# A change to a kernel

A Trainium2 kernel in Tile. Each change is traced through the code before it is run; then its result is given, and at the end why.

## The inputs

From the reference program:

~~~python
D_MODEL = 1024
BATCH = 1
SEQ = 512
DEPTH = 1
A_HEADS = 16
A_HEAD_DIM = 64
A_WIDTH = A_HEADS * A_HEAD_DIM
DILATED_PATTERNS = ((128, 1), (512, 4), (2048, 16))
N_BUCKETS = 32
MAX_EXACT = N_BUCKETS // 2
MAX_DISTANCE = 2048
M_HEADS = 4
M_WIDTH = 2 * D_MODEL
M_HEAD_DIM = M_WIDTH // M_HEADS
CONV_K = 4
QKV_BLOCK = 4
CHUNK = 64
EPS = 1e-6
N_IN = 4 * A_WIDTH + 3 * M_WIDTH + 2 * D_MODEL
SPLIT_POINTS = (A_WIDTH, 2 * A_WIDTH, 3 * A_WIDTH, 4 * A_WIDTH, 4 * A_WIDTH + M_WIDTH, 4 * A_WIDTH + 2 * M_WIDTH, 4 * A_WIDTH + 3 * M_WIDTH)
kernel_name = 'hybrid_dilated_attn_mlstm_gated'
_first_inputs = setup_inputs
_narrow_inputs = setup_inputs
~~~

The reference program's inputs, by name, type and shape:

~~~text
x: float32 [1, 512, 1024]
norm_in_g: float32 [1, 1024]
w_in: float32 [1, 1024, 12288]
gate_b: float32 [1, 2048]
conv_w: float32 [1, 4, 2048]
conv_b: float32 [1, 2048]
wq_m: float32 [1, 512, 4, 4]
wk_m: float32 [1, 512, 4, 4]
wv_m: float32 [1, 512, 4, 4]
w_if: float32 [1, 6144, 8]
b_if: float32 [1, 8]
head_norm_g: float32 [1, 2048]
skip_m: float32 [1, 2048]
w_pa: float32 [1, 1024, 1024]
w_pb: float32 [1, 2048, 1024]
w_out: float32 [1, 1024, 1024]
rel_bias: float32 [32, 16]
norm_out_g: float32 [1024]
~~~

## The kernel

This version passes the check below. Lines that stand in the diff are not repeated here, as marked.

~~~python
# ... lines 1 to 3 stand in the diff
import concourse.bass as bass
import concourse.tile as tile
from concourse import mybir
from concourse._compat import with_exitstack
F32 = mybir.dt.float32
F32R = mybir.dt.float32r
I32 = mybir.dt.int32
AF = mybir.ActivationFunctionType
OP = mybir.AluOpType
P = 128
T = 512
NT = T // P
D = 1024
NK = D // P
MW = 2048
NMT = MW // P
HEADS_A = 16
HEADS_M = 4
EPS = 1e-6
NEG = -1.0e30
# ... lines 24 to 54 stand in the diff
        PE.matmul(ps, ll, rh, start=False, stop=last)
    def rsqrt(v, n, name):
        y = small(name + "_y", n)
        t = small(name + "_t", n)
        V.tensor_scalar(y.bitcast(I32), v.bitcast(I32), -0.5, float(0x5F3759DF), op0=OP.mult, op1=OP.add)
        for _ in range(3):
            V.tensor_tensor(t, y, y, op=OP.mult)
            V.tensor_tensor(t, t, v, op=OP.mult)
            V.tensor_scalar(t, t, -0.5, 1.5, op0=OP.mult, op1=OP.add)
            V.tensor_tensor(y, y, t, op=OP.mult)
# ... lines 65 to 77 stand in the diff
        order += [a["win"][CZM + 4 * h + c] for c in range(4)]
        order += [a["wpb"][h, c] for c in range(4)]
    for p in range(HEADS_A // 2):
        if p % 2 == 0:
            order += [a["win"][CV + p], a["win"][CV + p + 1]]
        order += [a["win"][c + p] for c in (CQ, CK, CZA)]
    for d in range(NK):
        order += [a["win"][CG + d], a["win"][CG + NK + d]]
    order += [a["wpa"][d] for d in range(NK)]
# ... lines 87 to 96 stand in the diff
    def weights(ahead=NAHEAD):
        while len(ready) < min(len(order), used[0] + 1 + ahead):
            load_weights()
        used[0] += 1
# ... lines 101 to 107 stand in the diff
        V.tensor_scalar(ms, ss, 1.0 / D, EPS, op0=OP.mult, op1=OP.add)
        r = rsqrt(ms, 1, "rx")
        V.tensor_scalar(xin[t], xin[t], r, None, op0=OP.mult)
        xs.append(xin[t])
    xh, xl = [], []
    for k in range(NK):
        ps = sc_bank("xT")
        for t in range(NT):
            PE.transpose(ps[:, t * P:(t + 1) * P], xs[t][:, k * P:(k + 1) * P], ident)
        h = slot("xh", F32R)[:, :T]
        l = slot("xl", F32R)[:, :T]
        g = pc[:, PC_NG + k:PC_NG + k + 1]
        A.activation(h, ps, AF.Copy, scale=g)
        V.scalar_tensor_tensor(l, ps, g, h.bitcast(F32), op0=OP.mult, op1=OP.subtract)
        xh.append(h)
        xl.append(l)
    def proj_t(name):
        hi, lo = weights()
        ps = mm_bank(name)
        for k in range(NK):
            c = slice(k * P, (k + 1) * P)
            mm3(ps, hi[:, c], lo[:, c], xh[k], xl[k], k == 0, k == NK - 1)
        return ps
    def proj_n(name):
        hl = [weights(), weights(NAHEAD - 1)]
        for t in range(NT):
            ps = mm_bank(name)[:, :256]
            tt = slice(t * P, (t + 1) * P)
            for k in range(NK):
                hi, lo = hl[k // 4]
# ... lines 138 to 151 stand in the diff
        V.tensor_scalar(c, xm[:, 0:T], w(0), half[:, 64 + ct:65 + ct], op0=OP.mult, op1=OP.add)
        for j in range(1, 4):
            V.scalar_tensor_tensor(c, xm[:, j:j + T], w(j), c, op0=OP.mult, op1=OP.add)
        th = slot("cth")[:, :T]
        A.activation(th, c, AF.Tanh)
        V.scalar_tensor_tensor(c, th, 1.0, c, op0=OP.add, op1=OP.mult)
        return c
    def split(src, name, n=T):
        h = slot(name + "h", F32R)[:, :n]
        l = slot(name + "l", F32R)[:, :n]
        A.activation(h, src, AF.Copy)
        V.tensor_sub(l, src, h.bitcast(F32))
        return h, l
    ust = [[slot("ust", F32R)[:, :512].rearrange("p (c m) -> p c m", c=4) for _ in range(4)] for _ in range(2)]
    def fold_gates():
        for m in range(2):
            for q in range(4):
# ... lines 169 to 178 stand in the diff
            u = slot("usum")[:, :128].rearrange("p (c g) -> p c g", c=NMT)
            first = True
            for n in ns:
                for o in range(4):
                    if first:
                        V.tensor_copy(u, wrep[n][:, :, o, :])
                        first = False
                    else:
                        V.tensor_add(u, u, wrep[n][:, :, o, :])
            for q in range(4):
                for g in range(2):
                    src = u[:, 4 * q:4 * q + 4, 4 * g:4 * g + 4]
                    uh = ust[m][q][:, :, 32 * g:32 * g + 4]
                    V.tensor_copy(uh, src)
                    V.tensor_sub(ust[m][q][:, :, 64 + 32 * g:68 + 32 * g], src, uh.bitcast(F32))
    def block_mats(names, h):
# ... lines 195 to 201 stand in the diff
        bq, bk = block_mats(("bqt", "bkt"), h)
        ps = sc_bank("M")
        for c in range(4):
            cc = slice(c * P, (c + 1) * P)
            PE.matmul(ps[:, cc], bk[:, cc], bq[:, cc], start=True, stop=True)
        Mh, Ml = slot("Mh", F32R)[:, :512], slot("Ml", F32R)[:, :512]
        sc = 512.0 ** -0.5
# ... lines 209 to 216 stand in the diff
    for ct in range(NMT):
        h, c = divmod(ct, 4)
        ps = proj_t("xm")
        if c == 0:
            Mh, Ml = fold_qk(h)
            sps = [sc_bank("S") for _ in range(3)]
# ... lines 223 to 234 stand in the diff
        kh, kl = split(ps, "kp")
        mh, ml = split(m[:, 3:], "xm")
        if ct == 0:
            fold_gates()
        for i, (w, x) in enumerate(((1, mh), (1, ml), (0, ch), (0, cl))):
            PE.matmul(gps, ust[w][ct // 4][:, ct % 4, :], x, start=ct == 0 and i == 0,
                      stop=ct == NMT - 1 and i == 3)
        for j in range(NT):
            t0 = j * P
            q0 = min(t0, T - 256)
            b, o = ((0, 0), (1, 0), (2, 0), (2, 256))[j]
            ss = slice(t0, t0 + P)
            mm3(sps[b][:, o:o + T - q0], kh[:, ss], kl[:, ss], ch[:, q0:], cl[:, q0:], c == 0 and j < 3, c == 3 and j != 2)
        if c == 3:
            sr = wide("sraw")
            A.activation(sr[:, 0:512], sps[0], AF.Copy)
            A.activation(sr[:, 512:896], sps[1][:, :384], AF.Copy)
            A.activation(sr[:, 896:1152], sps[2][:, :256], AF.Copy)
            A.activation(sr[:, 1152:1280], sps[2][:, 384:], AF.Copy)
            sraw.append(sr)
    def row(name, dt=F32):
        return slot(name, dt)[:4, :T]
    s1, s2, li, f = row("s1"), row("s2"), row("li"), row("f")
    V.tensor_copy(s2, gps[96:100])
    V.tensor_add(f, gps[32:36], s2)
    V.tensor_scalar(f, f, bif[:, 1:2], None, op0=OP.add)
    V.tensor_copy(s1, gps[64:68])
    V.tensor_add(li, gps[0:4], s1)
    V.tensor_scalar(li, li, bif[:, 0:1], None, op0=OP.add)
    nab, ex, u1, lnu, d1, t1 = (row(n) for n in ("nab", "ex", "u1", "lnu", "d1", "t1"))
    V.scalar_tensor_tensor(nab, f, -1.0, f, op0=OP.mult, op1=OP.min)
    A.activation(ex, nab, AF.Exp)
    V.tensor_scalar(u1, ex, 1.0, None, op0=OP.add)
    A.activation(lnu, u1, AF.Ln)
    V.scalar_tensor_tensor(d1, u1, -1.0, ex, op0=OP.add, op1=OP.subtract)
    V.tensor_scalar(t1, ex, 0.5, -1.0, op0=OP.mult, op1=OP.add)
    V.tensor_mul(d1, d1, t1)
    V.tensor_add(lnu, lnu, d1)
    lf = row("lf")
    V.scalar_tensor_tensor(lf, f, 0.0, lnu, op0=OP.min, op1=OP.subtract)
    ones = row("ones")
    G.memset(ones, 1.0)
    bb, aa, AA, em = row("bb"), row("aa"), row("AA"), row("em")
    V.tensor_tensor_scan(bb, ones, lf, 0.0, op0=OP.mult, op1=OP.add)
    V.tensor_sub(aa, li, bb)
    V.tensor_tensor_scan(AA, aa, aa, 0.0, op0=OP.max, op1=OP.max)
    V.tensor_add(em, bb, AA)
    A.activation(em, em, AF.Exp, scale=-1.0)
    ps = sc_bank("aT")
    for t in range(NT):
# ... lines 285 to 298 stand in the diff
        th = [slot("tho")[:, :T] for _ in range(NT)]
        for c in range(2):
            for t, ps in proj_n("om"):
                A.activation(th[t][:, 256 * c:256 * c + 256], ps, AF.Tanh, scale=0.5)
        return th
    def silu2(ps, name):
        z = slot(name)[:, :T]
        A.activation(z, ps, AF.Tanh, scale=0.5)
        V.scalar_tensor_tensor(z, z, 1.0, ps, op0=OP.add, op1=OP.mult)
        return z
    def head(h):
        bv, = block_mats(("bv",), h)
        ps = sc_bank("Abc")
        PE.matmul(ps, sel[:, h, :], Ah, start=True, stop=False)
        PE.matmul(ps, sel[:, h, :], Al, start=False, stop=True)
        Abc = slot("Abc")[:, :T]
        A.activation(Abc, ps, AF.Copy)
        wh, wl = wide_t("Wh"), wide_t("Wl")
        sr = sraw[h]
        off = (0, 512, 896, 1152)
        for j in range(NT):
            t0 = j * P
            n = T - t0
            aj = aT[:, j, 0, h:h + 1]
            e = slot("E")[:, :n]
            V.scalar_tensor_tensor(e[:, :P], Abc[:, t0:t0 + P], aj, cmask, op0=OP.subtract, op1=OP.max)
            A.activation(e[:, :P], e[:, :P], AF.Exp, scale=-1.0)
            if n > P:
                A.activation(e[:, P:], Abc[:, t0 + P:], AF.Exp, scale=-1.0, bias=aj)
            oo = slice(off[j], off[j] + n)
            V.tensor_mul(e, sr[:, oo], e)
            A.activation(wh[:, oo], e, AF.Copy)
            V.tensor_sub(wl[:, oo], e, wh[:, oo].bitcast(F32))
# ... lines 332 to 338 stand in the diff
            ps = sc_bank("v")
            for c in range(4):
                cc = slice(c * P, (c + 1) * P)
                PE.matmul(ps[:, cc], xm[c][:, s * P:(s + 1) * P], bv[:, cc], start=True, stop=True)
            v1, v2 = slot("vh", F32R)[:, :514], slot("vl", F32R)[:, :514]
            G.memset(v1[:, 512:].bitcast(F32), 1.0)
            G.memset(v2[:, 512:].bitcast(F32), 0.0)
            A.activation(v1[:, :512], ps, AF.Copy)
            V.tensor_sub(v2[:, :512], ps, v1[:, :512].bitcast(F32))
            vh.append(v1)
            vl.append(v2)
        tho = gate_o(h)
        mv = small("mv", 8)
        rr = small("rr", 4)
        us = []
        for t in range(NT):
            pa = pv_bank("num")
            pb = pv_bank("num")
            for j in range(t + 1):
                tt = slice(off[j] + (t - j) * P, off[j] + (t - j + 1) * P)
                mm3(pa[:, :256], wh[:, tt], wl[:, tt], vh[j][:, :256], vl[j][:, :256], j == 0, j == t)
            for j in range(t + 1):
                tt = slice(off[j] + (t - j) * P, off[j] + (t - j + 1) * P)
                mm3(pb[:, :258], wh[:, tt], wl[:, tt], vh[j][:, 256:], vl[j][:, 256:], j == 0, j == t)
            u = tho[t]
            V.scalar_tensor_tensor(u[:, :256], tho[t][:, :256], 1.0, pa[:, :256], op0=OP.add, op1=OP.mult)
            V.scalar_tensor_tensor(u[:, 256:], tho[t][:, 256:], 1.0, pb[:, :256], op0=OP.add, op1=OP.mult)
            V.tensor_scalar(rr[:, t:t + 1], pb[:, 256:257], 2.0, None, op0=OP.mult)
            bs = small("bs", 6)
            V.bn_stats(bs, u)
            V.bn_aggr(mv[:, 2 * t:2 * t + 2], bs)
            us.append(u)
        V.scalar_tensor_tensor(rr, rr, -1.0, rr, op0=OP.mult, op1=OP.max)
        V.scalar_tensor_tensor(rr, aT[:, :, 1, h], 2.0, rr, op0=OP.mult, op1=OP.max)
        V.reciprocal(rr, rr)
        va = small("va", 4)
        V.tensor_mul(va, mv.rearrange("p (t w) -> p t w", w=2)[:, :, 1], rr)
        V.tensor_mul(va, va, rr)
        V.tensor_scalar(va, va, EPS, None, op0=OP.add)
        rs = rsqrt(va, 4, "rh")
        V.tensor_mul(rs, rs, rr)
        for t in range(NT):
            V.tensor_scalar(us[t], us[t], mv[:, 2 * t:2 * t + 1], rs[:, t:t + 1], op0=OP.subtract, op1=OP.mult)
        z = [silu2(proj_t("zm"), "zm") for c in range(4)]
# ... lines 383 to 389 stand in the diff
            ct = 4 * h + c
            ps = sc_bank("hT")
            for t in range(NT):
                PE.transpose(ps[:, t * P:(t + 1) * P], us[t][:, c * P:(c + 1) * P], ident)
            V.scalar_tensor_tensor(sx[c], ps, hs[:, ct:ct + 1], sx[c], op0=OP.mult, op1=OP.add)
            V.tensor_mul(z[c], sx[c], z[c])
            h_, l_ = split(z[c], "y")
            yh.append(h_)
            yl.append(l_)
        for dp in range(4):
            hi, lo = weights()
            for dd in range(2):
                d = 2 * dp + dd
                ps = mm_bank("ym")
                for c in range(4):
                    cc = slice(c * 256 + dd * P, c * 256 + (dd + 1) * P)
                    mm3(ps, hi[:, cc], lo[:, cc], yh[c], yl[c], c == 0, c == 3)
                if h == 0:
                    ym[d] = slot("ymacc")[:, :T]
                    A.activation(ym[d], ps, AF.Copy)
# ... lines 410 to 430 stand in the diff
        if h == 0:
            fr = rel_rows()
    yaf = []
    vv = None
    for p in range(HEADS_A // 2):
        if p % 2 == 0:
            vv = []
            for t, ps in proj_n("va"):
                v = slot("va", F32R)[:, :512].rearrange("p (h w c) -> p h w c", h=4, w=2)
                src = ps.rearrange("p (h c) -> p h c", h=4)
                A.activation(v[:, :, 0, :], src, AF.Copy, scale=0.5)
                V.scalar_tensor_tensor(v[:, :, 1, :], src, 0.5, v[:, :, 0, :].bitcast(F32),
                                       op0=OP.mult, op1=OP.subtract)
                vv.append(v)
        qps = proj_t("qa")
        qh = [slot("qh", F32R)[:, :T] for _ in range(2)]
        ql = [slot("ql", F32R)[:, :T] for _ in range(2)]
        for w in range(2):
            src = qps[64 * w:64 * w + 64]
            for o in (0, 64):
                A.activation(qh[w][o:o + 64], src, AF.Copy, scale=0.125)
            for o in (0, 64):
                V.scalar_tensor_tensor(ql[w][o:o + 64], src, 0.125, qh[w][64 * w:64 * w + 64].bitcast(F32),
                                       op0=OP.mult, op1=OP.subtract)
        kps = proj_t("ka")
        kk = [slot("kk", F32R)[:, :T] for _ in range(2)]
        for w in range(2):
            src = kps[64 * w:64 * w + 64]
            o, o2 = 64 * w, 64 - 64 * w
            A.activation(kk[w][o:o + 64], src, AF.Copy)
            V.tensor_sub(kk[w][o2:o2 + 64], src, kk[w][o:o + 64].bitcast(F32))
        z = silu2(proj_t("za"), "za")
        ya = slot("ya")[:, :T]
        tmp = slot("yt")[:, :T]
# ... lines 465 to 472 stand in the diff
                n = P * (i + 1)
                N = max(n, 256)
                ps = sc_bank("sa")
                qq = slice(i * P, (i + 1) * P)
                PE.matmul(ps[:, :N], qh[w][:, qq], kk[w][:, :N], start=True, stop=False)
                PE.matmul(ps[:, :N], ql[w][:, qq], kk[w][:, :N], start=False, stop=True)
                s = pt[:, P * (i * (i + 1) // 2):][:, :n]
                mx, sm = small("mx", 1), small("sm", 1)
                V.tensor_tensor_reduce(s, ps[:, :n], tb[:, 512 - n:], op0=OP.add, op1=OP.min, scale=-1.0,
                                       scalar=3.0e38, accum_out=mx)
                A.activation(s, s, AF.Exp, scale=-1.0, bias=mx, accum_out=sm)
                V.reciprocal(sm, sm)
                V.tensor_scalar(s, s, sm, None, op0=OP.mult)
                pr.append(s)
            po = pv_bank("pv")
            pth, ptl = wide_t("pTh"), wide_t("pTl")
            off = (0, 512, 896, 1152)
            for j in range(NT):
                t0 = j * P
                q0 = min(t0, T - 256)
                ps = sc_bank("pT")
                for i in range(j, NT):
                    PE.transpose(ps[:, i * P:(i + 1) * P], pr[i][:, t0:t0 + P], ident)
                th, tl = pth[:, off[j]:off[j] + T - q0], ptl[:, off[j]:off[j] + T - q0]
                if q0 < t0:
                    G.memset(th[:, :t0 - q0].bitcast(F32), 0.0)
                    G.memset(tl[:, :t0 - q0].bitcast(F32), 0.0)
                A.activation(th[:, t0 - q0:], ps[:, t0:], AF.Copy)
                V.tensor_sub(tl[:, t0 - q0:], ps[:, t0:], th[:, t0 - q0:].bitcast(F32))
                lv = vv[j][:, 2 * (p % 2) + w].rearrange("p w c -> p (w c)")
                PE.matmul(po[:, q0:], lv, th, start=j == 0, stop=False)
                PE.matmul(po[:, q0:], lv, tl, start=False, stop=j == NT - 1)
            o, o2 = 64 * w, 64 - 64 * w
            A.activation(tmp[o:o + 64], po[o2:o2 + 64], AF.Copy)
            V.tensor_add(ya[o:o + 64], po[o:o + 64], tmp[o:o + 64])
        V.tensor_mul(ya, ya, z)
        yaf.append(ya)
    ga = []
    for d in range(NK):
        for g in range(2):
            ps = proj_t("gate")
            th = slot("thg")[:, :T]
            A.activation(th, ps, AF.Tanh, scale=0.5, bias=hs[:, 32 + 8 * g + d:33 + 8 * g + d])
            if g == 0:
# ... lines 517 to 524 stand in the diff
        hi, lo = weights()
        ps = mm_bank("ya")
        for c in range(NK):
            cc = slice(c * P, (c + 1) * P)
            mm3(ps, hi[:, cc], lo[:, cc], yah[c], yal[c], c == 0, c == NK - 1)
        V.scalar_tensor_tensor(ga[d], ga[d], 1.0, ps, op0=OP.add, op1=OP.mult)
        V.tensor_add(ga[d], ga[d], ym[d])
        h_, l_ = split(ga[d], "mg")
# ... lines 533 to 540 stand in the diff
            wl_ = wide_t("woh"), wide_t("wol")
        else:
            wl_ = None
        pieces = []
        for c in range(2):
            cc = slice(512 * c, 512 * c + 512)
            if wl_ is None:
                pieces.append(split(raw[:, cc], "wo"))
            else:
                A.activation(wl_[0][:, cc], raw[:, cc], AF.Copy)
                V.tensor_sub(wl_[1][:, cc], raw[:, cc], wl_[0][:, cc].bitcast(F32))
                pieces.append((wl_[0][:, cc], wl_[1][:, cc]))
        woh.append([x[0] for x in pieces])
# ... lines 554 to 561 stand in the diff
            ps = mm_bank("out")
            for d in range(NK):
                mm3(ps, mh[d][:, tt], ml[d][:, tt], woh[d][c], wol[d][c], d == 0, d == NK - 1)
            V.scalar_tensor_tensor(xr[:, cc], ps, 0.5, xr[:, cc], op0=OP.mult, op1=OP.add)
            junk = slot("junk")[:, :T]
            A.activation(junk, xr[:, cc], AF.Square, accum_out=sq[:, c:c + 1])
        ms = small("mso", 1)
        V.tensor_add(ms, sq[:, 0:1], sq[:, 1:2])
        V.tensor_scalar(ms, ms, 1.0 / D, EPS, op0=OP.mult, op1=OP.add)
        r = rsqrt(ms, 1, "ro")
# ... lines 572 to 579 stand in the diff
NWIDE = 4
NWT = 4
def _bucket(dist):
    with np.errstate(divide="ignore"):
        d = np.maximum(dist, 16).astype(np.float32) / np.float32(16)
        large = 16 + (np.log(d) / np.float32(math.log(2048 / 16)) * np.float32(16)).astype(np.int32)
    return np.where(dist < 16, dist, np.minimum(large, 31))
def _constants():
    j = np.arange(640)
    dist = 511 - j
    ok = (dist >= 0) & (j < 639)
    count = (ok & (dist <= 128)).astype(np.int64) + (ok & (dist % 4 == 0)) + (ok & (dist % 16 == 0))
    lnmask = np.where(count > 0, np.log(np.maximum(count, 1)), NEG).astype(np.float32)
    b = _bucket(np.clip(dist, 0, 511))
    onehot = (np.arange(32)[:, None] == b[None, :]).astype(np.float32)
    s, t = np.arange(P)[:, None], np.arange(P)[None, :]
    return {
        "onehot": onehot,
        "lnmask": np.ascontiguousarray(np.broadcast_to(lnmask, (16, 640))),
        "ident": np.eye(P, dtype=np.float32),
        "cmask": np.where(t < s, BIG, 0.0).astype(np.float32),
        "sel": np.ascontiguousarray(np.broadcast_to(np.eye(4, dtype=np.float32)[:, :, None], (4, 4, P))),
    }
def _layouts(i):
    def cols(v, n):
        return v.reshape(n, P).T
    w = i["w_in"][0]
    tform = w.reshape(NK, P, 96, P).transpose(2, 1, 0, 3).reshape(96, P, 1024)
    nform = w.reshape(2, 4, P, 48, 256).transpose(3, 0, 2, 1, 4).reshape(96, P, 1024)
    win = tform.copy()
    for c0, c1 in ((CV, CZA), (COM, CG)):
        win[c0:c1] = nform[c0:c1]
    pc = np.concatenate([
        cols(i["norm_in_g"][0], NK),
        i["conv_w"][0].reshape(4, NMT, P).transpose(2, 1, 0).reshape(P, 64),
        cols(i["conv_b"][0], NMT), cols(i["head_norm_g"][0], NMT), cols(i["skip_m"][0], NMT),
        cols(i["gate_b"][0], NMT)], axis=1)
    def blockdiag(m, transposed):
        o = np.zeros((NMT, 32, 4, 32, 4), m.dtype)
        m = m.reshape(NMT, 32, 4, 4)
        for g in range(32):
            o[:, g, :, g, :] = m[:, g].transpose(0, 2, 1) if transposed else m[:, g]
        return o.reshape(HEADS_M, 4, P, P).transpose(0, 2, 1, 3).reshape(HEADS_M, P, 512)
    mats = (i["wq_m"][0], i["wk_m"][0], i["wv_m"][0])
    brow = np.stack([m.reshape(NMT, P, 4).transpose(1, 0, 2) for m in mats], axis=1)
    wrep = np.repeat(i["w_if"][0].reshape(3, NMT, 32, 1, 32), 4, axis=3).reshape(3, NMT, P, 4, 8)
    wrep = wrep.transpose(0, 2, 1, 3, 4)
    return {
        "x": i["x"][0],
        "win": win,
        "wpb": i["w_pb"][0].reshape(4, 4, P, 4, 256).transpose(0, 3, 2, 1, 4).reshape(4, 4, P, 1024),
        "wpa": i["w_pa"][0].reshape(NK, P, NK, P).transpose(2, 1, 0, 3).reshape(NK, P, 1024),
        "w_out": i["w_out"][0],
        "pc": pc,
        "bqt": blockdiag(mats[0], True),
        "bkt": blockdiag(mats[1], True),
        "bv": blockdiag(mats[2], False),
        "brow": brow,
        "wrep": wrep,
        "bif": i["b_if"][0].reshape(2, 4).T,
        "rel_bias": i["rel_bias"],
        "norm_out_g": i["norm_out_g"],
    }
def kernel(**inputs):
    import concourse.bacc as _bacc
    from concourse.bass_utils import run_bass_kernel_spmd as _run
    host = {k: np.asarray(v) for k, v in inputs.items()}
    feeds = {**_layouts(host), **_constants()}
    nc = _bacc.Bacc("TRN2", target_bir_lowering=False, num_devices=1)
    arrays, aps = {}, {}
    for name, v in feeds.items():
        v = np.ascontiguousarray(v)
        arrays[f"in_{name}_dram"] = v
        aps[name] = nc.dram_tensor(f"in_{name}_dram", v.shape, mybir.dt.from_np(v.dtype), kind="ExternalInput").ap()
    out = nc.dram_tensor("out_0_dram", (T, D), F32, kind="ExternalOutput").ap()
    with tile.TileContext(nc) as tc:
        hybrid_layer(tc, aps, out)
    r = _run(nc, [arrays], core_ids=[0])
    return r.results[0]["out_0_dram"].reshape(1, T, D)
~~~

## The check

Each version is built for the chip and then run in the instruction-level simulator with its race detector on. The run must end, and the outputs must be finite and agree with the reference within bounds. A version can fail by a data race, a semaphore race, a deadlock, NaN or inf, wrong values, a read of memory that it has not written, or a refusal by the build. The simulator fills memory that was never written with NaN and refuses most reads of bytes that still belong to an earlier tile. Tile gives a tile its slot at its first write; tiles of one tag take their slots in the order in which the code first writes them, while other ready work may be reordered; a deadlock over slots is found when the kernel is built.

## Change 1, to the kernel above

~~~diff
--- before.py
+++ after.py
@@ -1,3 +1,4 @@
+import heapq
 import math
 from contextlib import ExitStack
 import numpy as np
@@ -24,31 +25,257 @@
 BIG = 1.0e30
 CQ, CK, CV, CZA, CXM, CZM, COM, CG = 0, 8, 16, 24, 32, 48, 64, 80
 PC_NG, PC_CW, PC_CB, PC_HG, PC_SK, PC_GB, PC_N = 0, 8, 72, 88, 104, 120, 136
+class Buf:
+    def __init__(self, make, tag, row, psum=False):
+        self.make, self.tag, self.row, self.psum = make, tag, row, psum
+        self.real, self.left, self.log = None, 0, []
+    def get(self):
+        if self.real is None:
+            self.real = self.make()
+        return self.real
+class View:
+    def __init__(self, buf, shadow, chain=()):
+        self.buf, self.shadow, self.chain = buf, shadow, chain
+    def then(self, f):
+        return View(self.buf, f(self.shadow), self.chain + (f,))
+    def get(self):
+        x = self.buf.get()
+        for f in self.chain:
+            x = f(x)
+        return x
+    def __getitem__(self, key):
+        return self.then(lambda x: x[key])
+    def rearrange(self, *a, **k):
+        return self.then(lambda x: x.rearrange(*a, **k))
+    def to_broadcast(self, s):
+        return self.then(lambda x: x.to_broadcast(s))
+    def bitcast(self, d):
+        return self.then(lambda x: x.bitcast(d))
+    @property
+    def cols(self):
+        return math.prod(self.shadow.shape[1:])
+    def box(self):
+        ap = self.shadow.ap
+        if self.buf.psum:
+            return 0, 1, 0, 1
+        if self.buf.row is None:
+            o = self.shadow.offset
+            return 0, 1, o, o + 1 + sum(s * (n - 1) for s, n in ap)
+        p, f = divmod(self.shadow.offset, self.buf.row)
+        return p, p + ap[0][1], f, f + 1 + sum(s * (n - 1) for s, n in ap[1:])
+class Op:
+    def __init__(self, eng, fn, args, kw, prio):
+        self.eng, self.fn, self.args, self.kw, self.prio = eng, fn, args, kw, prio
+        self.need, self.users, self.allocs = set(), [], []
+        self.ready = 0.0
+class Recorder:
+    ENGINES = ("tensor", "vector", "scalar", "gpsimd", "sync")
+    def __init__(self, nc, base):
+        self.nc, self.base, self.ops = nc, base, []
+        self.caps, self.order = {}, {}
+        self.ahead = 0
+    def engine(self, name):
+        rec = self
+        class Proxy:
+            def __getattr__(self, fn):
+                return lambda *a, **k: rec.add(name, fn, a, k)
+        return Proxy()
+    def buf(self, make, shape, dt, tag=None, cap=1, psum=False, dram=False):
+        steps, s = [], 1
+        for n in reversed(shape):
+            steps.insert(0, [s, n])
+            s *= n
+        shadow = bass.AP(tensor=self.base, offset=0, ap=steps)
+        if dt != F32:
+            shadow = shadow.bitcast(dt)
+        if tag is not None:
+            self.caps[tag] = cap
+        return View(Buf(make, tag, None if dram else s // shape[0], psum), shadow)
+    def add(self, eng, fn, args, kw):
+        op = Op(eng, fn, args, kw, len(self.ops) - self.ahead)
+        ins = [x for x in (*args[1:], *(v for k, v in kw.items() if k != "accum_out")) if isinstance(x, View)]
+        outs = [x for x in (args[0], kw.get("accum_out")) if isinstance(x, View)]
+        for v in ins:
+            self.depend(op, v, False)
+        for v in outs:
+            self.depend(op, v, True)
+        op.bufs = {v.buf for v in (*ins, *outs)}
+        for b in op.bufs:
+            b.left += 1
+        op.cost, op.after = self.cost(op, ins, outs)
+        self.ops.append(op)
+    def depend(self, op, v, write):
+        b, (p0, p1, f0, f1) = v.buf, v.box()
+        if not b.log and b.tag is not None:
+            assert write
+            op.allocs.append(b)
+            self.order.setdefault(b.tag, []).append(b)
+            b.first = op
+        elif b.tag is not None and b.first is not op:
+            op.need.add(b.first)
+        keep = []
+        for e in b.log:
+            o, w, q0, q1, g0, g1 = e
+            if o is not op and (w or write) and p0 < q1 and q0 < p1 and f0 < g1 and g0 < f1:
+                op.need.add(o)
+                if write and p0 <= q0 and q1 <= p1 and f0 <= g0 and g1 <= f1:
+                    continue
+            keep.append(e)
+        keep.append((op, write, p0, p1, f0, f1))
+        b.log = keep
+    @staticmethod
+    def cost(op, ins, outs):
+        if not outs:
+            return 60, 100
+        out, n = outs[0], outs[0].cols
+        src = ins[0] if ins else out
+        if op.fn == "dma_start":
+            return 60, 0
+        if op.eng == "tensor":
+            if op.fn == "transpose":
+                return 4 * 64 / 2.4 if n > 8 else 27, 250
+            rate = 1 if src.shadow.dtype == F32R else 4
+            if rate == 1 and n < 256:
+                return 213, 250
+            return max(rate * n / 2.4, 213 if rate == 4 else 0), 250
+        if op.eng == "scalar":
+            extra = sum(93 for k in ("scale", "bias") if isinstance(op.kw.get(k), View))
+            extra += 93 if "accum_out" in op.kw else 0
+            return 0.833 * n + (50 if src.buf.psum else 93) + extra, 140
+        if op.eng == "gpsimd":
+            return 2.0 * n + 40 if op.fn != "memset" else 0.9 * n + 30, 140
+        fast = op.fn in ("tensor_scalar", "tensor_copy", "memset") and not src.buf.psum
+        per = 0.52 if fast else 1.04
+        if op.fn in ("bn_stats",):
+            n = src.cols
+        if op.fn == "reciprocal":
+            per = 6.25
+        if op.fn == "tensor_tensor_scan":
+            per = 2.08
+        return per * n + 68, 140
+    def issue(self, reserve):
+        todo = {}
+        for op in self.ops:
+            op.users, op.ready = [], 0.0
+            todo[op] = len(op.need)
+        for op in self.ops:
+            for o in op.need:
+                o.users.append(op)
+        free = dict(self.caps)
+        left = {b: b.left for op in self.ops for b in op.bufs}
+        pending = {t: list(bs) for t, bs in self.order.items()}
+        ready = {e: [] for e in self.ENGINES}
+        idle = {e: 0.0 for e in self.ENGINES}
+        link, hw = 0.0, 0.0
+        events, seq, done = [], 0, []
+        def at(t, kind, what):
+            nonlocal seq
+            seq += 1
+            heapq.heappush(events, (t, seq, kind, what))
+        def room(op):
+            for b in op.allocs:
+                earlier = pending[b.tag].index(b)
+                if free[b.tag] < 1 + min(earlier, reserve.get(b.tag, 1 << 30)):
+                    return False
+            return True
+        for op in self.ops:
+            if not todo[op]:
+                at(0.0, "ready", op)
+        while events:
+            now = events[0][0]
+            while events and events[0][0] <= now:
+                _, _, kind, what = heapq.heappop(events)
+                if kind == "ready":
+                    heapq.heappush(ready[what.eng], (what.prio, id(what), what))
+                elif kind == "free":
+                    free[what.tag] += 1
+            for e in self.ENGINES:
+                if idle[e] > now or not ready[e]:
+                    continue
+                blocked, op = [], None
+                while ready[e]:
+                    x = heapq.heappop(ready[e])
+                    if room(x[2]):
+                        op = x[2]
+                        break
+                    blocked.append(x)
+                    if len(blocked) > 40:
+                        break
+                for x in blocked:
+                    heapq.heappush(ready[e], x)
+                if op is None:
+                    continue
+                for b in op.allocs:
+                    free[b.tag] -= 1
+                    pending[b.tag].remove(b)
+                done.append(op)
+                op.start = now
+                end = now + op.cost
+                idle[e] = end
+                at(end, "idle", e)
+                seen = end + op.after
+                if e == "sync":
+                    shape = next(x.shadow.shape for x in op.args if isinstance(x, View))
+                    hw = max(hw, now) + 450
+                    begin = max(link, hw + 650)
+                    link = begin + max(math.prod(shape) * 4 / 359, 64)
+                    seen = link + 900
+                for u in op.users:
+                    lag = 0 if e == u.eng == "tensor" else op.after
+                    u.ready = max(u.ready, seen if e == "sync" else end + lag)
+                    todo[u] -= 1
+                    if not todo[u]:
+                        at(max(u.ready, now), "ready", u)
+                for b in op.bufs:
+                    left[b] -= 1
+                    if not left[b] and b.tag is not None:
+                        at(seen, "free", b)
+        if len(done) < len(self.ops):
+            return None
+        return max(idle.values()), done
+    def run(self, reserves):
+        best = None
+        for r in reserves:
+            got = self.issue(r)
+            if got is not None and (best is None or got[0] < best[0]):
+                best = got
+        for op in best[1]:
+            a = [x.get() if isinstance(x, View) else x for x in op.args]
+            k = {n: x.get() if isinstance(x, View) else x for n, x in op.kw.items()}
+            getattr(getattr(self.nc, op.eng), op.fn)(*a, **k)
+        return best[0]
 @with_exitstack
 def hybrid_layer(ctx, tc, a, out):
     nc = tc.nc
-    V, A, PE, G = nc.vector, nc.scalar, nc.tensor, nc.gpsimd
+    R = Recorder(nc, a["win"].tensor)
+    V, A, PE, G, SP = (R.engine(e) for e in ("vector", "scalar", "tensor", "gpsimd", "sync"))
     cpool = ctx.enter_context(tc.tile_pool(name="const", bufs=1))
     upool = ctx.enter_context(tc.tile_pool(name="slots", bufs=1))
     wpool = ctx.enter_context(tc.tile_pool(name="weights", bufs=1))
     spool = ctx.enter_context(tc.tile_pool(name="small", bufs=1))
     dpool = ctx.enter_context(tc.tile_pool(name="dram", bufs=1, space=bass.MemoryType.DRAM))
     psum = ctx.enter_context(tc.tile_pool(name="psum", bufs=1, space=bass.MemoryType.PSUM))
-    def slot(name, dt=F32, p=P, n=516):
-        return upool.tile([p, n], dt, name=name, tag="u", bufs=NSLOT)
-    def bank(tag, name, bufs):
-        return psum.tile([P, 512], F32, name=name, tag=tag, bufs=bufs)
+    def tile_of(pool, shape, dt, name, tag, cap, psum=False):
+        return R.buf(lambda: pool.tile(shape, dt, name=name, tag=tag, bufs=cap), shape, dt, tag, cap, psum)
+    def slot(name, dt=F32):
+        return tile_of(upool, [P, 516], dt, name, "u", NSLOT)
     def mm_bank(name):
-        return bank("mm", name, 2)
+        return tile_of(psum, [P, 512], F32, name, "mm", 2, True)
     def sc_bank(name):
-        return bank("x", name, 6)
+        return tile_of(psum, [P, 512], F32, name, "x", 6, True)
     pv_bank = sc_bank
-    def wide(name, dt=F32, n=1280):
-        return upool.tile([P, n], dt, name=name, tag="w1280", bufs=NWIDE)
-    def wide_t(name, n=1408):
-        return upool.tile([P, n], F32R, name=name, tag="w1408", bufs=NWT)
+    def wide(name, dt=F32):
+        return tile_of(upool, [P, 1280], dt, name, "w1280", NWIDE)
+    def wide_t(name):
+        return tile_of(upool, [P, 1408], F32R, name, "w1408", NWT)
     def small(name, n):
-        return spool.tile([P, n], F32, name=name, tag=name, bufs=3)
+        return tile_of(spool, [P, 8], F32, name, "small", NSMALL)[:, :n]
+    def const(name, shape, dt=F32):
+        return R.buf(lambda: cpool.tile(shape, dt, name=name), shape, dt)
+    def raw_chunk(name, p=P):
+        return tile_of(wpool, [P, 1024], F32, name, "raw", NRAW)[:p]
+    def dram(name, shape):
+        return R.buf(lambda: dpool.tile(shape, F32, name=name), shape, F32, dram=True)
     def mm3(ps, lh, ll, rh, rl, first, last):
         PE.matmul(ps, lh, rh, start=first, stop=False)
         PE.matmul(ps, lh, rl, start=False, stop=False)
@@ -65,13 +292,13 @@
         return y
     xin = []
     for t in range(NT):
-        xt = wpool.tile([P, D], F32, name="xin", tag="raw", bufs=NRAW)
-        nc.sync.dma_start(xt, a["x"][t * P:(t + 1) * P, :])
+        xt = raw_chunk("xin")
+        SP.dma_start(xt, a["x"][t * P:(t + 1) * P, :])
         xin.append(xt)
-    ident = cpool.tile([P, P], F32, name="ident")
-    nc.scalar.dma_start(ident, a["ident"])
-    pc = cpool.tile([P, PC_N], F32, name="pc")
-    nc.scalar.dma_start(pc, a["pc"])
+    ident = const("ident", [P, P], F32)
+    SP.dma_start(ident, a["ident"])
+    pc = const("pc", [P, PC_N], F32)
+    SP.dma_start(pc, a["pc"])
     order = [a["win"][CXM + c] for c in range(NMT)]
     for h in range(HEADS_M):
         order += [a["win"][COM + 4 * h + c] for c in range(4)]
@@ -87,10 +314,10 @@
     ready = []
     used = [0]
     def load_weights():
-        raw = wpool.tile([P, 1024], F32, name="raw", tag="raw", bufs=NRAW)
-        nc.sync.dma_start(raw, order[len(ready)])
-        hi = wpool.tile([P, 1024], F32R, name="whi", tag="whi", bufs=NHL)
-        lo = wpool.tile([P, 1024], F32R, name="wlo", tag="wlo", bufs=NHL)
+        raw = raw_chunk("raw")
+        SP.dma_start(raw, order[len(ready)])
+        hi = tile_of(wpool, [P, 1024], F32R, "whi", "whi", NHL)
+        lo = tile_of(wpool, [P, 1024], F32R, "wlo", "wlo", NHL)
         A.activation(hi, raw, AF.Copy)
         V.tensor_sub(lo, raw, hi.bitcast(F32))
         ready.append((hi, lo))
@@ -101,7 +328,7 @@
         return ready[used[0] - 1]
     xs = []
     for t in range(NT):
-        sq = wpool.tile([P, 1024], F32, name="sq", tag="whi", bufs=NHL)
+        sq = tile_of(wpool, [P, 1024], F32, "sq", "whi", NHL)
         ss = small("ss", 1)
         A.activation(sq, xin[t], AF.Square, accum_out=ss)
         ms = small("ms", 1)
@@ -138,14 +365,14 @@
                 c = slice((k % 4) * 256, (k % 4 + 1) * 256)
                 mm3(ps, xh[k][:, tt], xl[k][:, tt], hi[:, c], lo[:, c], k == 0, k == NK - 1)
             yield t, ps
-    half = cpool.tile([P, 96], F32, name="half")
+    half = const("half", [P, 96], F32)
     V.tensor_scalar(half[:, 0:80], pc[:, PC_CW:PC_CW + 80], 0.5, None, op0=OP.mult)
-    hs = cpool.tile([P, 48], F32, name="hs")
+    hs = const("hs", [P, 48], F32)
     V.tensor_scalar(hs, pc[:, PC_HG:PC_HG + 48], 0.5, None, op0=OP.mult)
-    cmask = cpool.tile([P, P], F32, name="cmask")
-    nc.scalar.dma_start(cmask, a["cmask"])
-    bif = cpool.tile([4, 2], F32, name="bif")
-    nc.scalar.dma_start(bif, a["bif"])
+    cmask = const("cmask", [P, P], F32)
+    SP.dma_start(cmask, a["cmask"])
+    bif = const("bif", [4, 2], F32)
+    SP.dma_start(bif, a["bif"])
     def conv_silu(xm, ct):
         c = slot("conv")[:, :T]
         w = lambda j: half[:, ct * 4 + j:ct * 4 + j + 1]
@@ -169,10 +396,10 @@
                 G.memset(ust[m][q].bitcast(F32), 0.0)
         wrep = []
         brow = slot("brow")[:, :192].rearrange("p (n c o) -> p n c o", n=3, o=4)
-        nc.scalar.dma_start(brow, a["brow"])
+        SP.dma_start(brow, a["brow"])
         for n in range(3):
             w = slot("wrep")[:, :512].rearrange("p (c o g) -> p c o g", c=NMT, o=4)
-            nc.scalar.dma_start(w, a["wrep"][n])
+            SP.dma_start(w, a["wrep"][n])
             V.tensor_mul(w, w, brow[:, n, :, :, None].to_broadcast([P, NMT, 4, 8]))
             wrep.append(w)
         for m, ns in ((0, (0, 1)), (1, (2,))):
@@ -195,7 +422,7 @@
         out_ = []
         for n in names:
             b = slot(n)[:, :512]
-            nc.sync.dma_start(b, a[n][h])
+            SP.dma_start(b, a[n][h])
             out_.append(b)
         return out_
     def fold_qk(h):
@@ -209,8 +436,8 @@
         A.activation(Mh, ps, AF.Copy, scale=sc)
         V.scalar_tensor_tensor(Ml, ps, sc, Mh.bitcast(F32), op0=OP.mult, op1=OP.subtract)
         return Mh, Ml
-    xmd = dpool.tile([NMT, P, T], F32, name="xmd")
-    sxd = dpool.tile([NMT, P, T], F32, name="sxd")
+    xmd = dram("xmd", [NMT, P, T])
+    sxd = dram("sxd", [NMT, P, T])
     gps = pv_bank("gates")
     sps = None
     sraw = []
@@ -223,12 +450,12 @@
         m = slot("xm")[:, :T + 3]
         G.memset(m[:, 0:3], 0.0)
         A.activation(m[:, 3:], ps, AF.Copy)
-        nc.scalar.dma_start(xmd[ct], m[:, 3:])
+        SP.dma_start(xmd[ct], m[:, 3:])
         xc = conv_silu(m, ct)
         ch, cl = split(xc, "xc")
         s = slot("sx")[:, :T]
         V.tensor_scalar(s, xc, hs[:, 16 + ct:17 + ct], None, op0=OP.mult)
-        nc.scalar.dma_start(sxd[ct], s)
+        SP.dma_start(sxd[ct], s)
         ps = sc_bank("kp")
         cc = slice(c * P, (c + 1) * P)
         mm3(ps, Mh[:, cc], Ml[:, cc], ch, cl, True, True)
@@ -285,14 +512,14 @@
         tt = slice(t * P, (t + 1) * P)
         PE.transpose(ps[:, 8 * t:8 * t + 4], aa[:, tt], ident[:4, :4])
         PE.transpose(ps[:, 8 * t + 4:8 * t + 8], em[:, tt], ident[:4, :4])
-    aT = cpool.tile([P, NT, 2, 4], F32, name="aT")
+    aT = const("aT", [P, NT, 2, 4], F32)
     V.tensor_copy(aT.rearrange("p t w h -> p (t w h)"), ps[:, :32])
     Ah, Al = row("Ah", F32R), row("Al", F32R)
     A.activation(Ah, AA, AF.Copy)
     V.tensor_sub(Al, AA, Ah.bitcast(F32))
-    selr = cpool.tile([4, 4, P], F32, name="selr")
-    nc.scalar.dma_start(selr, a["sel"])
-    sel = cpool.tile([4, 4, P], F32R, name="sel")
+    selr = const("selr", [4, 4, P], F32)
+    SP.dma_start(selr, a["sel"])
+    sel = const("sel", [4, 4, P], F32R)
     V.tensor_copy(sel, selr)
     ym = [None] * NK
     def gate_o(h):
@@ -332,7 +559,7 @@
         xm = []
         for c in range(4):
             x_ = slot("xmr")[:, :T]
-            nc.sync.dma_start(x_, xmd[4 * h + c])
+            SP.dma_start(x_, xmd[4 * h + c])
             xm.append(x_)
         vh, vl = [], []
         for s in range(NT):
@@ -383,7 +610,7 @@
         sx = []
         for c in range(4):
             x_ = slot("sxr")[:, :T]
-            nc.sync.dma_start(x_, sxd[4 * h + c])
+            SP.dma_start(x_, sxd[4 * h + c])
             sx.append(x_)
         yh, yl = [], []
         for c in range(4):
@@ -410,21 +637,21 @@
                 else:
                     V.tensor_add(ym[d], ym[d], ps)
     def rel_rows():
-        onehot = wpool.tile([32, 640], F32, name="onehot", tag="raw", bufs=NRAW)
-        nc.scalar.dma_start(onehot, a["onehot"])
-        relb = cpool.tile([32, HEADS_A], F32, name="relb")
-        nc.scalar.dma_start(relb, a["rel_bias"])
-        lnm = wpool.tile([16, 640], F32, name="lnm", tag="raw", bufs=NRAW)
-        nc.scalar.dma_start(lnm, a["lnmask"])
-        frow = wpool.tile([16, 640], F32, name="frow", tag="raw", bufs=NRAW)
+        onehot = raw_chunk("onehot", 32)[:, :640]
+        SP.dma_start(onehot, a["onehot"])
+        relb = const("relb", [32, HEADS_A], F32)
+        SP.dma_start(relb, a["rel_bias"])
+        lnm = raw_chunk("lnm", 16)[:, :640]
+        SP.dma_start(lnm, a["lnmask"])
+        frow = raw_chunk("frow", 16)[:, :640]
         for c0 in (0, 320):
             ps = sc_bank("frow")[:16, :320]
             PE.matmul(ps, relb, onehot[:, c0:c0 + 320], start=True, stop=True)
             V.tensor_add(frow[:, c0:c0 + 320], ps, lnm[:, c0:c0 + 320])
-        fd = dpool.tile([16, 640], F32, name="fd")
-        nc.scalar.dma_start(fd, frow)
-        fr = dpool.tile([16, P, 640], F32, name="fr")
-        nc.scalar.dma_start(fr, fd[:, None, :].to_broadcast([16, P, 640]))
+        fd = dram("fd", [16, 640])
+        SP.dma_start(fd, frow)
+        fr = dram("fr", [16, P, 640])
+        SP.dma_start(fr, fd[:, None, :].to_broadcast([16, P, 640]))
         return fr
     for h in range(HEADS_M):
         head(h)
@@ -465,8 +692,8 @@
         for w in range(2):
             hd = 2 * p + w
             tb = slot("tb")[:, :512]
-            nc.sync.dma_start(tb, bass.AP(tensor=fr.tensor, offset=fr.offset + hd * P * 640 + 127,
-                                          ap=[[639, P], [1, 512]]))
+            SP.dma_start(tb, fr[hd].then(lambda r: bass.AP(tensor=r.tensor, offset=r.offset + 127,
+                                                           ap=[[639, P], [1, 512]])))
             pt = wide("p")
             pr = []
             for i in range(NT):
@@ -517,8 +744,8 @@
                 ga.append(th)
             else:
                 V.scalar_tensor_tensor(ym[d], th, 1.0, ym[d], op0=OP.add, op1=OP.mult)
-    go = cpool.tile([P, D], F32, name="go")
-    nc.sync.dma_start(go, a["norm_out_g"][None, :].to_broadcast([P, D]))
+    go = const("go", [P, D], F32)
+    SP.dma_start(go, a["norm_out_g"][None, :].to_broadcast([P, D]))
     mh, ml, woh, wol = [], [], [], []
     yah, yal = zip(*[split(y, "ya") for y in yaf])
     for d in range(NK):
@@ -533,8 +760,8 @@
         mh.append(h_)
         ml.append(l_)
     for d in range(NK):
-        raw = wpool.tile([P, 1024], F32, name="raw", tag="raw", bufs=NRAW)
-        nc.sync.dma_start(raw, a["w_out"][d * P:(d + 1) * P, :])
+        raw = raw_chunk("raw")
+        SP.dma_start(raw, a["w_out"][d * P:(d + 1) * P, :])
         if d < 2:
             wl_ = wide("woh", F32R), wide("wol", F32R)
         elif d < 4:
@@ -554,8 +781,8 @@
         wol.append([x[1] for x in pieces])
     for t in range(NT):
         tt = slice(t * P, (t + 1) * P)
-        xr = wpool.tile([P, D], F32, name="xr", tag="raw", bufs=NRAW)
-        nc.sync.dma_start(xr, a["x"][tt, :])
+        xr = raw_chunk("xr")
+        SP.dma_start(xr, a["x"][tt, :])
         sq = small("sq2", 2)
         for c in range(2):
             cc = slice(512 * c, 512 * c + 512)
@@ -572,8 +799,11 @@
         for c in range(2):
             cc = slice(512 * c, 512 * c + 512)
             V.scalar_tensor_tensor(xr[:, cc], xr[:, cc], r, go[:, cc], op0=OP.mult, op1=OP.mult)
-            nc.sync.dma_start(out[tt, cc], xr[:, cc])
-NSLOT = 52
+            SP.dma_start(out[tt, cc], xr[:, cc])
+    with tc.manual_schedule():
+        print("predicted", R.run([{"u": k, "mm": 0, "x": 2, "small": 8} for k in (0, 4, 8, 16, 64)]))
+NSMALL = 40
+NSLOT = 51
 NRAW = 4
 NHL = 4
 NAHEAD = 2
~~~

### Trace

1. The hunks, in order.
- Adds `import heapq`.
- Adds `Buf`, `View`, `Op` and `Recorder`. Instructions are recorded with dependencies, list-scheduled, then emitted by `run`. The engines become proxies. `small` moves to one tag "small" of `[P, 8]` tiles with `NSMALL` slots. `const`, `raw_chunk` and `dram` are new.
- `xin`, `ident`, `pc`, the weights and `sq` use the new helpers, with tags "raw", "whi" and "wlo".
- `half`, `hs`, `cmask`, `bif`, `brow`, `wrep` and the block matrices: the same, with every DMA issued through `SP`.
- `xmd` and `sxd` become recorded DRAM buffers. `aT`, `selr`, `sel` and the reloads follow.
- `rel_rows`: `onehot`, `lnm` and `frow` become slices of `[P, 1024]` "raw" tiles.
- `tb`: the skewed access pattern is built through `then`.
- `go`, `raw`, `xr` and the output DMA, already on `nc.sync`, now go through `SP`. `R.run` is called under `tc.manual_schedule()`. `NSLOT` goes from 52 to 51 and `NSMALL` is 40.

2. Semaphores. The diff adds no wait or increment. `run` replays real instructions on real tiles, so Tile derives its dependencies from the emitted order. The deciding question is whether that order respects every true dependency of the source order. What `tc.manual_schedule()` does inside the builder is not printed, and the Trainium skill does not say.

3. Operand classification. `add` takes `args[0]` and `accum_out` as outputs and every other `View` as an input. All printed calls put the destination first. For the final `SP.dma_start(out[tt, cc], ...)` the destination is a raw AP, so `outs` is empty and `cost` returns `60, 100`. The shape in `issue` then comes from `xr`, which is a `View`. The eight stores write disjoint blocks of `out`.

4. Does `depend` drop a hazard? An entry is discarded only when a new write fully covers it, and the writer first gets an edge to it. For an in-place op such as `V.tensor_scalar(xin[t], xin[t], r, ...)`, the read entry is logged first. The write then needs the DMA and the `Square` reader, and `o is not op` skips itself. An op becomes ready only after every op in `need` has been appended to `done`, so emission is topological.

5. SBUF boxes. With `row = 516`, `qh[w][64:128]` has offset 33024, and `divmod` gives partition 64, column 0. The box is partitions 64 to 128 and columns 0 to 512. `ust[m][q][:, :, 32:36]` spans columns 32 to 32+1+384+3 = 420, which is wider than the true footprint and therefore safe. All dtypes are 4 bytes, so `bitcast` keeps the element counts. A broadcast step of 0 adds nothing to the box.

6. PSUM accumulation order. `box` returns `0, 1, 0, 1` for any PSUM view, so all writes to one tile form a chain in source order. Consider `sps[2]`, which holds two groups. For `c == 0`, `j = 2` starts, and `j = 3` writes columns 256 to 512 with `start` false. The Trainium skill page "PSUM — Partial Sum Buffer" states that `first_mm` clears the bits of the whole bank, and that a later matmul without it overwrites where the bit is clear. The chain keeps `j = 2` ahead of `j = 3`. Matmuls of other tiles now interleave, but they go to other banks. The `gps` chain likewise keeps `ct == 0 and i == 0` first.

7. PSUM readers. Two reads get no edge from the recorder, for example `A.activation(h, ps, ...)` and the vector op on the same `ps`. Here the vector op reads `h` and so follows it. The four `qh` activations and the `ql` ops of the other `w` could overlap on `qps`. Tile serialises same-bank pairs of two engines within a tile, and that covers this case.

8. DRAM boxes. `xmd[ct]` covers `ct*65536` to `(ct+1)*65536`. The reload `xmd[4*h+c]` has the same box: 0 for h=0, c=0, and 15 for h=3, c=3. It therefore needs the store. `fd` is written whole before the broadcast reads it.

9. The `tb` pattern. `fr[hd]` already carries `hd*P*640` = `hd*81920`, so the offset equals the old one. The last element is 127 + 639·127 + 511 = 81791, below 81920. For hd = 15 it stays inside `fr`. The shadow box overlaps the full write of `fr`, so the read is emitted after it.

10. First reads. `depend` asserts that a tagged buffer is first written, and each printed tile begins with a DMA, memset, matmul or compute write. `raw_chunk("onehot", 32)[:, :640]` is written and read over the same region. `small(name, n)` is read only in `[:, :n]`. `mv` gets columns 0 to 8 from four `bn_aggr` calls, and `rr` gets 4 columns, all before their whole-tile reads. The largest `n` is 8, which fits.

11. Slots. In `issue`, `free[tag]` starts at the same `cap` that is passed as `bufs`. A buffer is freed only after its last op has been appended to `done`. Every emitted first write therefore follows all accessors of some released tile, and the emitted order can run serially. No op allocates two buffers of one tag: the `tensor_tensor_reduce` allocates only `mx` under "small", and the `Exp` only `sm`. For "small", one head holds `mv`, `rr`, `va`, two `rsqrt` tiles and up to four `bs`, well under 40.

12. Can every schedule stall? If all five `issue` calls return `None`, `best[1]` raises during the build. With reserve 64 on "u", which exceeds the cap of 51, a buffer needs room for all its earlier pending buffers, and that mimics source order. For "x" the reserve is only 2. During `ct` the live set is `gps`, three `sps` and `kp`, which is 5 of 6. A later bank taken ahead of two or more earlier pending ones needs 3 free banks, and it is held until its readers obtain "u" slots. For "mm" with reserve 0, the projections are held back by the "whi" and "wlo" order, where no reserve is listed. The cut-off `len(blocked) > 40` can also hide a runnable op, although priority follows source order and the earliest op comes first. The peak "u" demand against 51 depends on omitted lines and cannot be counted here. One success out of five suffices.

13. Space. "u" loses 2080 bytes per partition. "small" takes 40 × 32 = 1280 bytes, where about twenty tags of three slots stood before. The "raw" tiles were already sized at 4096 bytes. The total shrinks. PSUM stays at 2 + 6 = 8 banks.

14. Engines and neighbours. The moved DMAs are plain fp32 copies without cast or transpose, and the Trainium skill page "DMA: Bandwidth & Descriptors" allows these on the sync queue. That page also warns that one queue does not order two DMAs. The store and reload of `xmd`, and `fd` to `fr` to `tb`, rely on Tile's waits on tile dependencies, and steps 8 and 9 give the right emitted order for them. `accum_out` belongs to the same call as its op, so reordering does not split hidden engine state.

15. Weighing. No certain fault appears in the printed lines. The possible ones, in order of meeting, are a stalled recorder schedule or a builder refusal, then a slot deadlock, then a missed edge. The riskiest new access is the reload of `xmd` and `sxd` on the same queue as their stores. It is closed by `op.need.add(o)` on overlapping boxes, followed by Tile's waits. The version is expected to pass.

Verdict before the run: it passes the check (chance of passing: 66 in 100).

### Result

The version passed the check.

## Why change 1 passed

A near version deadlocked:

~~~text
DeadlockException: Deadlock detected!
Tile pTh_939 (needed by I-940, InstMemset from kernel.py::244) is waiting for a slot of tag 'w1408' of pool 'slots' (bufs=4); all of that tag's slots are held by pTh_925, pTh_931, pTl_928, pTl_936.
If the tiles on a line above must be live at the same time, raise bufs= for their tag or give some of them another tag.
  line 884, in kernel: with tile.TileContext(nc) as tc:
~~~

From that version to this one:

~~~diff
--- before.py
+++ after.py
@@ -111,4 +111,7 @@
             op.allocs.append(b)
             self.order.setdefault(b.tag, []).append(b)
+            b.first = op
+        elif b.tag is not None and b.first is not op:
+            op.need.add(b.first)
         keep = []
         for e in b.log:
@@ -237,7 +240,5 @@
             if got is not None and (best is None or got[0] < best[0]):
                 best = got
-        for n,op in enumerate(best[1]):
-            for b in op.allocs:
-                if b.tag=='w1408': print(n,op.start,op.fn,op.prio,b.tag)
+        for op in best[1]:
             a = [x.get() if isinstance(x, View) else x for x in op.args]
             k = {n: x.get() if isinstance(x, View) else x for n, x in op.kw.items()}
~~~

The weak place is slot accounting in `issue`. `room` checks, and `issue` charges, a slot only for the op whose `op.allocs` holds the buffer, the first write in source order, whereas Tile gives the slot at the first write emitted. The two differ for a tile written in disjoint pieces. In the attention loop at `j = 3`, `t0 = 384` and `q0 = 256`, so `G.memset(th[:, :t0 - q0]...)` writes columns 1152 to 1280 of `pth`. These overlap no earlier write (0 to 512, 512 to 896, 896 to 1152), and the memset has no inputs. Without `op.need.add(b.first)` it has no dependency, so it is ready at time 0 and takes an uncounted slot.

The message names a memset, I-940, whose `pTh_939` waits on 'w1408' while `pTh_925`, `pTh_931`, `pTl_928` and `pTl_936` hold all 4 slots. These four tiles were likely taken by the early memsets of two heads. `Wh` and `Wl` share the tag, so earlier work likely could not proceed either. The build stopped, so no program was produced.

The rule comes from the code: every access to a tagged buffer must be emitted after the op that was charged its slot. `b.first = op` and the `elif` branch enforce this. The simulator pass settles nothing about the chip (not run).

The trace in hindsight. Step 11 decided the forecast, but it did not name the line that makes it hold. "Every emitted first write therefore follows all accessors of some released tile" is true only because of `op.need.add(b.first)`, which no step quotes. No step examined the slot accounting of tiles written in disjoint pieces, such as `pth`. Step 12 is wrong that the "u" demand depends on omitted lines, because every marked gap in the listing is printed in the diff. Step 13 says about twenty small tags stood before, where the code has sixteen; its conclusion that the total shrinks holds. Step 2 left `manual_schedule` unknown, and step 12 did not count "u" demand. The pass settles that at least one `issue` call finished with 51 slots, and that the build accepted the order and the space. The risk ranked highest, the `xmd` reload, was not the one the near version hit.

To carry over. When a change adds its own scheduler that counts pool slots, check that the op charged for a slot is always the first emitted write to that tile. Look first at input-free writes, such as a memset to a disjoint part of the tile, which overlap-based dependencies leave unordered.
